# Initial load of x split by column halves, with the PE transposes started per half

A Trainium2 kernel in raw Bass, reviewed for correctness before it was run.

## The reference

~~~python
import jax, jax.numpy as jnp
from jax import lax
import numpy as np
D_MODEL = 2048
BATCH = 1
SEQ = 256
DEPTH = 1
HEAD_DIM = 128
EPS = 1e-6
GDN_HEADS = 8
GDN_WIDTH = GDN_HEADS * HEAD_DIM
GDN_CONV = 4
GDN_CHUNK = 64
SWA_GROUPS = ((128, 1), (512, 4), (2048, 16))
SWA_HEADS_PER_GROUP = 4
SWA_HEADS = SWA_HEADS_PER_GROUP * len(SWA_GROUPS)
SWA_WIDTH = SWA_HEADS * HEAD_DIM
SWA_OUT_WIDTH = SWA_HEADS_PER_GROUP * HEAD_DIM
SWA_BLOCK = 128
ROPE_THETA = 10000.0
NEG_INF = -1e30
D_FF = 4 * D_MODEL
IN_SIZES = (3 * GDN_WIDTH, GDN_WIDTH, GDN_HEADS, GDN_HEADS, 3 * SWA_WIDTH, D_MODEL, D_MODEL)
IN_COLS = sum(IN_SIZES)
kernel_name = "hybrid_gdn_dilated_swa_block"
def _rmsnorm(x, w):
    x32 = x.astype(jnp.float32)
    y = x32 * lax.rsqrt(jnp.mean(jnp.square(x32), axis=-1, keepdims=True) + EPS)
    return (y * w.astype(jnp.float32)).astype(x.dtype)
def _l2norm(x):
    x32 = x.astype(jnp.float32)
    return x32 * lax.rsqrt(jnp.sum(jnp.square(x32), axis=-1, keepdims=True) + EPS)
def _split_cols(t):
    points, acc = [], 0
    for sz in IN_SIZES[:-1]:
        acc += sz
        points.append(acc)
    return jnp.split(t, points, axis=-1)
def _causal_conv(x, w):
    c = x.shape[-1]
    return lax.conv_general_dilated(
        x, w[:, None, :].astype(x.dtype), window_strides=(1,),
        padding=((GDN_CONV - 1, 0),), dimension_numbers=("NWC", "WIO", "NWC"),
        feature_group_count=c)
def _rope(x, positions):
    half = HEAD_DIM // 2
    inv_freq = ROPE_THETA ** (-jnp.arange(half, dtype=jnp.float32) / half)
    ang = positions.astype(jnp.float32)[..., None] * inv_freq
    cos = jnp.concatenate([jnp.cos(ang), jnp.cos(ang)], -1)[:, :, None, :]
    sin = jnp.concatenate([jnp.sin(ang), jnp.sin(ang)], -1)[:, :, None, :]
    x32 = x.astype(jnp.float32)
    rot = jnp.concatenate([-x32[..., half:], x32[..., :half]], -1)
    return (x32 * cos + rot * sin).astype(x.dtype)
def _gdn_chunked(q, k, v, g, beta):
    b, s, h, d = q.shape
    n = s // GDN_CHUNK
    def chunks(t):
        t = t.reshape((b, n, GDN_CHUNK, h) + t.shape[3:])
        return jnp.moveaxis(t, 3, 1)
    q, k, v, g, beta = (chunks(t) for t in (q, k, v, g, beta))
    G = jnp.cumsum(g, axis=-1)
    idx = jnp.arange(GDN_CHUNK)
    incl = idx[:, None] >= idx[None, :]
    strict = idx[:, None] > idx[None, :]
    diff = G[..., :, None] - G[..., None, :]
    decay = jnp.where(incl, jnp.exp(jnp.where(incl, diff, 0.0)), 0.0)
    k_beta = k * beta[..., None]
    a_kk = jnp.where(strict, jnp.einsum("bhnid,bhnjd->bhnij", k_beta, k) * decay, 0.0)
    eye = jnp.eye(GDN_CHUNK, dtype=q.dtype)
    rhs = jnp.concatenate([v * beta[..., None], k_beta * jnp.exp(G)[..., None]], axis=-1)
    sol = lax.linalg.triangular_solve(eye + a_kk, rhs, left_side=True, lower=True,
                                      unit_diagonal=True)
    u, w = sol[..., :d], sol[..., d:]
    a_qk = jnp.where(incl, jnp.einsum("bhnid,bhnjd->bhnij", q, k) * decay, 0.0)
    q_dec = q * jnp.exp(G)[..., None]
    g_last = G[..., -1]
    k_dec = k * jnp.exp(g_last[..., None] - G)[..., None]
    def step(state, inp):
        u_c, w_c, qd_c, aqk_c, kd_c, gl_c = inp
        v_new = u_c - jnp.einsum("bhcd,bhde->bhce", w_c, state)
        o_c = (jnp.einsum("bhcd,bhde->bhce", qd_c, state)
               + jnp.einsum("bhij,bhje->bhie", aqk_c, v_new))
        state = (state * jnp.exp(gl_c)[..., None, None]
                 + jnp.einsum("bhcd,bhce->bhde", kd_c, v_new))
        return state, o_c
    xs = tuple(jnp.moveaxis(t, 2, 0) for t in (u, w, q_dec, a_qk, k_dec, g_last))
    state0 = jnp.zeros((b, h, d, v.shape[-1]), q.dtype)
    _, o = lax.scan(step, state0, xs)
    o = jnp.moveaxis(o, 0, 2)
    return jnp.moveaxis(o, 1, 3).reshape(b, s, h, -1)
def _gdn_branch(qkv, z, a, bta, conv_w, a_log, dt_bias, norm_w):
    b, s, _ = qkv.shape
    qkv = jax.nn.silu(_causal_conv(qkv, conv_w))
    q, k, v = jnp.split(qkv, 3, axis=-1)
    q = _l2norm(q.reshape(b, s, GDN_HEADS, HEAD_DIM)) * (HEAD_DIM ** -0.5)
    k = _l2norm(k.reshape(b, s, GDN_HEADS, HEAD_DIM))
    v = v.reshape(b, s, GDN_HEADS, HEAD_DIM).astype(jnp.float32)
    beta = jax.nn.sigmoid(bta.astype(jnp.float32))
    g = -jnp.exp(a_log.astype(jnp.float32)) * jax.nn.softplus(
        a.astype(jnp.float32) + dt_bias.astype(jnp.float32))
    o = _gdn_chunked(q, k, v, g, beta)
    o = o * lax.rsqrt(jnp.mean(jnp.square(o), axis=-1, keepdims=True) + EPS)
    zh = z.reshape(b, s, GDN_HEADS, HEAD_DIM).astype(jnp.float32)
    o = o * norm_w.astype(jnp.float32) * jax.nn.silu(zh)
    return o.reshape(b, s, GDN_WIDTH).astype(qkv.dtype)
def _dilated_window_attention(q, k, v, n_back, dil):
    b, s, h, dh = q.shape
    L = s // dil
    nb = -(-L // SWA_BLOCK)
    Lp = nb * SWA_BLOCK
    def by_residue(t):
        t = t.reshape(b, L, dil, h, dh).transpose(0, 2, 1, 3, 4)
        t = jnp.pad(t, ((0, 0), (0, 0), (0, Lp - L), (0, 0), (0, 0)))
        return t.reshape(b, dil, nb, SWA_BLOCK, h, dh)
    def with_prev(t):
        prev = jnp.pad(t, ((0, 0), (0, 0), (1, 0), (0, 0), (0, 0), (0, 0)))[:, :, :-1]
        return jnp.concatenate([prev, t], axis=3)
    qb = by_residue(q)
    kk = with_prev(by_residue(k))
    vv = with_prev(by_residue(v))
    qi = jnp.arange(SWA_BLOCK)[:, None] + SWA_BLOCK
    kj = jnp.arange(2 * SWA_BLOCK)[None, :]
    dist = qi - kj
    blk = jnp.arange(nb)[:, None, None]
    valid = (dist >= 0) & (dist <= n_back) & ((blk - 1) * SWA_BLOCK + kj >= 0)
    scores = jnp.einsum("bdnqhc,bdnkhc->bdnhqk", qb, kk).astype(jnp.float32) * (HEAD_DIM ** -0.5)
    scores = jnp.where(valid[:, None], scores, NEG_INF)
    lse = jax.nn.logsumexp(scores, axis=-1)
    p = jnp.exp(scores - lse[..., None])
    o = jnp.einsum("bdnhqk,bdnkhc->bdnqhc", p.astype(v.dtype), vv)
    o = o.reshape(b, dil, Lp, h, dh)[:, :, :L].transpose(0, 2, 1, 3, 4).reshape(b, s, h, dh)
    lse = lse.transpose(0, 1, 2, 4, 3).reshape(b, dil, Lp, h)[:, :, :L]
    lse = lse.transpose(0, 2, 1, 3).reshape(b, s, h)
    return o, lse
def _swa_branch(qkv, positions, q_norm_w, k_norm_w):
    b, s, _ = qkv.shape
    q, k, v = jnp.split(qkv, 3, axis=-1)
    q = _rope(_rmsnorm(q.reshape(b, s, SWA_HEADS, HEAD_DIM), q_norm_w), positions)
    k = _rope(_rmsnorm(k.reshape(b, s, SWA_HEADS, HEAD_DIM), k_norm_w), positions)
    v = v.reshape(b, s, SWA_HEADS, HEAD_DIM)
    outs, lses = [], []
    for gi, (window, dil) in enumerate(SWA_GROUPS):
        hs = slice(gi * SWA_HEADS_PER_GROUP, (gi + 1) * SWA_HEADS_PER_GROUP)
        o, lse = _dilated_window_attention(q[:, :, hs], k[:, :, hs], v[:, :, hs], window // dil, dil)
        outs.append(o.astype(jnp.float32))
        lses.append(lse)
    wts = jax.nn.softmax(jnp.stack(lses), axis=0)
    o = jnp.sum(jnp.stack(outs) * wts[..., None], axis=0)
    return o.reshape(b, s, SWA_OUT_WIDTH).astype(qkv.dtype)
def setup_inputs(seed: int = 0) -> dict:
    key = jax.random.key(seed)
    ks = jax.random.split(key, 18)
    f32 = jnp.float32
    x = jax.random.normal(ks[0], (BATCH, SEQ, D_MODEL), f32)
    positions = jnp.broadcast_to(jnp.arange(SEQ, dtype=jnp.int32)[None, :], (BATCH, SEQ))
    ln1_w = 1.0 + 0.02 * jax.random.normal(ks[1], (DEPTH, D_MODEL), f32)
    w_in = jax.random.normal(ks[2], (DEPTH, D_MODEL, IN_COLS), f32) * D_MODEL ** -0.5
    gdn_conv_w = jax.random.normal(ks[3], (DEPTH, GDN_CONV, 3 * GDN_WIDTH), f32) * 0.5
    gdn_a_log = jnp.log(jax.random.uniform(ks[4], (DEPTH, GDN_HEADS), f32, 1.0, 16.0))
    dt = jnp.exp(jax.random.uniform(ks[5], (DEPTH, GDN_HEADS), f32, np.log(1e-3), np.log(1e-1)))
    gdn_dt_bias = dt + jnp.log(-jnp.expm1(-dt))
    gdn_norm_w = 1.0 + 0.02 * jax.random.normal(ks[6], (DEPTH, HEAD_DIM), f32)
    w_gdn_proj = jax.random.normal(ks[7], (DEPTH, GDN_WIDTH, D_MODEL), f32) * GDN_WIDTH ** -0.5
    swa_q_norm_w = 1.0 + 0.02 * jax.random.normal(ks[8], (DEPTH, HEAD_DIM), f32)
    swa_k_norm_w = 1.0 + 0.02 * jax.random.normal(ks[9], (DEPTH, HEAD_DIM), f32)
    w_swa_proj = jax.random.normal(ks[10], (DEPTH, SWA_OUT_WIDTH, D_MODEL), f32) * SWA_OUT_WIDTH ** -0.5
    w_out = jax.random.normal(ks[11], (DEPTH, D_MODEL, D_MODEL), f32) * D_MODEL ** -0.5
    ln2_w = 1.0 + 0.02 * jax.random.normal(ks[12], (DEPTH, D_MODEL), f32)
    w_ff1 = jax.random.normal(ks[13], (DEPTH, D_MODEL, D_FF), f32) * D_MODEL ** -0.5
    w_ff2 = jax.random.normal(ks[14], (DEPTH, D_FF, D_MODEL), f32) * D_FF ** -0.5
    return {"x": x, "positions": positions, "ln1_w": ln1_w, "w_in": w_in,
            "gdn_conv_w": gdn_conv_w, "gdn_a_log": gdn_a_log, "gdn_dt_bias": gdn_dt_bias,
            "gdn_norm_w": gdn_norm_w, "w_gdn_proj": w_gdn_proj,
            "swa_q_norm_w": swa_q_norm_w, "swa_k_norm_w": swa_k_norm_w,
            "w_swa_proj": w_swa_proj, "w_out": w_out, "ln2_w": ln2_w,
            "w_ff1": w_ff1, "w_ff2": w_ff2}
def reference(x, positions, ln1_w, w_in, gdn_conv_w, gdn_a_log, gdn_dt_bias, gdn_norm_w,
              w_gdn_proj, swa_q_norm_w, swa_k_norm_w, w_swa_proj, w_out, ln2_w, w_ff1, w_ff2):
    for l in range(DEPTH):
        h = _rmsnorm(x, ln1_w[l])
        proj = jnp.einsum("bsd,de->bse", h, w_in[l])
        gdn_qkv, gdn_z, gdn_a, gdn_b, swa_qkv, gate_a, gate_b = _split_cols(proj)
        o_a = _gdn_branch(gdn_qkv, gdn_z, gdn_a, gdn_b, gdn_conv_w[l], gdn_a_log[l],
                          gdn_dt_bias[l], gdn_norm_w[l])
        o_b = _swa_branch(swa_qkv, positions, swa_q_norm_w[l], swa_k_norm_w[l])
        y_a = jnp.einsum("bse,ed->bsd", o_a, w_gdn_proj[l])
        y_b = jnp.einsum("bse,ed->bsd", o_b, w_swa_proj[l])
        mixed = jax.nn.sigmoid(gate_a) * y_a + jax.nn.sigmoid(gate_b) * y_b
        x = x + jnp.einsum("bsd,de->bse", mixed, w_out[l])
        h = _rmsnorm(x, ln2_w[l])
        u = jax.nn.relu(jnp.einsum("bsd,df->bsf", h, w_ff1[l]))
        x = x + jnp.einsum("bsf,fd->bsd", jnp.square(u), w_ff2[l])
    return x
_drawn_inputs = setup_inputs
def setup_inputs(seed=0):
    import zlib
    import numpy as np
    out = dict(_drawn_inputs(seed))
    spreads = {}
    factors = {'ln1_w': 4.594,
     'gdn_norm_w': 8.0,
     'swa_q_norm_w': 8.0,
     'swa_k_norm_w': 8.0,
     'ln2_w': 13.141}
    for name, (base, spread) in spreads.items():
        noise = np.random.default_rng([zlib.crc32(name.encode()), seed]).standard_normal(out[name].shape)
        drawn = base * np.exp(spread * noise) if base else spread * noise
        out[name] = __import__('jax').numpy.asarray(drawn.astype(out[name].dtype))
    for name, factor in factors.items():
        out[name] = (out[name] * factor).astype(out[name].dtype)
    return out
~~~

## The kernel before

This version passed the check below.

Parts that the change does not touch are left out, as marked.

~~~python
import math
from contextlib import ExitStack
import concourse.bass as bass
import numpy as np
from concourse import mybir
F32 = mybir.dt.float32
F32R = mybir.dt.float32r
I32 = mybir.dt.int32
ALU = mybir.AluOpType
ACT = mybir.ActivationFunctionType
AX_X = mybir.AxisListType.X
P = 128
TT = 2
D = 2048
KC = D // P
N = 512
EPS = 1e-6
HG = 8
GW = HG * P
CONV = 4
DILS = (1, 4, 16)
NG = len(DILS)
HS = 4
WINDOW = 128
SW = NG * HS * P
FF = 4 * D
SCALE = P ** -0.5
NEG = -1e30
SIG_MIN = -44.0
TWO_PI_PARTS = (6.28125, 0.0019350051879882812, 3.0199159819e-07)
COL_GDN = 0
COL_Z = 3 * GW
COL_AB = COL_Z + GW
COL_SWA = COL_AB + 2 * HG
COL_GA = COL_SWA + 3 * SW
COL_GB = COL_GA + D
BASE = 1152
RAW = 4
PIECES = 4
FIRST_SPLITS = {3: (0, 1), 7: (2,), 11: (3,)}
LEVELS = 6
EVENTS = """x_ready w_rows w_bcast w_head pos_ready w_ab ident_made ones_made tri_made res_made swa_mask_made
    gdn_mask_made pad_made rows_turned cols_made res_product res_mask x_turned x_split_hi x_split_lo
    x_square sincos table ab_hi ab_split a_sq a_ss a_ln a_rs a_t1 a_t2 a_t12 a_newton a_roped a_turned a_stored
    ab_done g_sums g_exps b_turned b_xc b_conv b_clamp b_sig b_silu b_sq b_ss b_nl b_rn b_out b_z w_q
    w_scores w_masked w_max w_nm w_exp w_pturned w_pt w_pv w_rs w_o n_load n_rg n_rb n_kv n_rows n_rk
    n_kd n_rv n_diff n_min n_decay n_kk n_lt0 n_LT n_aq0 n_aq n_Ls n_P n_Pc n_TU n_T n_U n_u n_w n_vn
    n_wT n_S n_o0 n_Sc n_ws n_qs n_vn1 n_qe n_o1 n_oc n_sq n_nss n_nl n_nr n_on n_out d_turned d_hi d_lo
    m_mixed x_back e_turned e_hi e_lo e_square u_squared u_turned u_hi u_lo stored c_gate angles ab_act
    ab_vec g_vec n_init""".split()
def build_block(nc, x, positions, inv_freq, ln1_w, w_in, conv_w, a_log, dt_bias, gdn_norm_w, w_gdn_proj,
                q_norm_w, k_norm_w, w_swa_proj, w_out, ln2_w, w_ff1, w_ff2, out):
    ctx = ExitStack()
    with ctx:
        KB = 1024
        def sb(name, shape, dt, at):
            return nc.alloc_sbuf_tensor_at(name, shape, dt, offset=int(at * KB) + BASE)
        raw = sb("raw", [P, RAW, 4, N], F32, 0)
        hi = sb("hi", [P, PIECES, 2, N], F32R, 32)
        lo = sb("lo", [P, PIECES, 2, N], F32R, 48)
        st_hi = sb("st_hi", [P, KC, TT * P], F32R, 64)
        st_lo = sb("st_lo", [P, KC, TT * P], F32R, 80)
        ident = sb("ident", [P, P], F32, 96)
        ones = sb("ones", [P, P], F32, 96.5)
        tri = sb("tri", [P, P], F32, 97)
        lncol = sb("lncol", [P, 2 * KC], F32, 97.5)
        convcol = sb("convcol", [P, CONV * 3 * HG], F32, 97.75)
        gnw = sb("gnw", [P, P], F32, 98.25)
        small = sb("small", [P, 256], F32, 98.75)
        ab_s = sb("ab_s", [P, TT, 2 * HG], F32, 99.75)
        gdn_qkv = sb("gdn_qkv", [P, 3, HG, TT * P], F32, 100)
        zs = sb("zs", [P, TT, HG, P], F32, 124)
        swa_mask = sb("swa_mask", [P, NG, 2, P], F32, 132)
        o_b = sb("o_b", [P, TT, HS * P], F32, 140)
        swa_qk = sb("swa_qk", [P, 2, NG * HS, TT * P], F32, 144)
        swa_v = sb("swa_v", [P, TT, SW], F32, 168)
        x_tok = sb("x_tok", [P, TT, D], F32, 100)
        x_scr = sb("x_scr", [P, D], F32, 116)
        rows = sb("rows", [P, 2, P], F32, 124)
        bc = sb("bc", [P, 2, P], F32, 125)
        ab_raw = sb("ab_raw", [P, KC, 2 * HG], F32, 126)
        ab_whi = sb("ab_whi", [P, KC, 2 * HG], F32R, 127)
        ab_wlo = sb("ab_wlo", [P, KC, 2 * HG], F32R, 128)
        pos_i = sb("pos_i", [P, TT], I32, 129)
        arg = sb("arg", [P, 2, TT, P // 2], F32, 129.25)
        turns = sb("turns", [P, 2, TT, P // 2], F32, 130.25)
        invf = sb("invf", [P, P // 2], F32, 131.25)
        res_ind = sb("res_ind", [16, NG, P], F32, 200.5)
        xs = sb("xs", [P, TT, HS, P], F32, 180)
        sq = sb("sq", [P, TT, HS, P], F32, 184)
        t1 = sb("t1", [P, TT, HS, P], F32, 188)
        t2 = sb("t2", [P, TT, HS, P], F32, 192)
        rope_c = sb("rope_c", [P, 2, TT, P], F32, 196)
        rope_s = sb("rope_s", [P, 2, TT, P], F32, 198)
        stage = sb("stage", [P, TT, N], F32, 180)
        xc = sb("xc", [P, HS, TT * P + CONV], F32, 184)
        y2 = [sb("y_even", [P, HS, TT * P], F32, 188.25), sb("y_odd", [P, HS, TT * P], F32, 206.5)]
        e2 = [sb("e_even", [P, HS, TT * P], F32, 192.25), sb("e_odd", [P, HS, TT * P], F32, 210.5)]
        qc = sb("qc", [P, NG, TT * P], F32, 196.25)
        sc = sb("sc", [P, NG * TT * P], F32, 199.25)
        pt = sb("pt", [P, NG * TT * P], F32, 202.25)
        gates = sb("gates", [P, 2, 4, TT, N], F32, 144)
        o_a = sb("o_a", [P, TT, HG, P], F32, 132)
        lmask = sb("lmask", [P, LEVELS + 1, P], F32, 203)
        kqv = sb("kqv", [P, 3, 4 * P], F32, 176)
        LT = sb("LT", [P, 4, P], F32, 182)
        aq = sb("aq", [P, 4, P], F32, 184)
        Ls = sb("Ls", [P, 2, 4, P], F32, 186)
        Pm = sb("Pm", [P, 4, P], F32, 190)
        Tm = sb("Tm", [P, 4, P], F32, 192)
        Um = sb("Um", [P, 4, P], F32, 194)
        rv = sb("rv", [P, 4, P], F32, 196)
        rk = sb("rk", [P, 4, P], F32, 198)
        kd = sb("kd", [P, 4, P], F32, 200)
        state = sb("state", [P, 2, P], F32, 202)
        mix_hi = sb("mix_hi", [P, KC, TT * P], F32R, 100)
        mix_lo = sb("mix_lo", [P, KC, TT * P], F32R, 116)
        mixed = sb("mixed", [P, TT, N], F32, 140)
        part_b = sb("part_b", [P, 4, TT, N], F32, 198)
        oa_hi = sb("oa_hi", [P, HG, TT * P], F32R, 176)
        oa_lo = sb("oa_lo", [P, HG, TT * P], F32R, 184)
        ob_hi = sb("ob_hi", [P, HS, TT * P], F32R, 214.75)
        ob_lo = sb("ob_lo", [P, HS, TT * P], F32R, 218.75)
        x1 = sb("x1", [P, TT, D], F32, 144)
        x_scr2 = sb("x_scr2", [P, D], F32, 192)
        u_hi = sb("u_hi", [P, FF // 2 // P, TT * P], F32R, 100)
        u_lo = sb("u_lo", [P, FF // 2 // P, TT * P], F32R, 160)
        us = sb("us", [P, TT, N], F32, 192)
        uq = sb("uq", [P, TT, N], F32, 196)
        acc = ctx.enter_context(nc.psum_tensor("acc", [P, TT, N], F32))
        wk = ctx.enter_context(nc.psum_tensor("wk", [P, 6, N], F32))
        tb = wk[:, 0:2, :]
        tbv = tb.rearrange("p a (b t) -> p (a b) t", t=TT * P)
        def col(a, n):
            return small[:, a:a + n]
        ssx, lnx, rstd1 = col(0, 2), col(2, 2), col(4, 2)
        ss8, ln8, rs8 = col(8, 8), col(16, 8), col(24, 8)
        mx, nm, sm, rsm = col(32, 2), col(34, 2), col(36, 2), col(38, 2)
        posf = col(40, 2)
        alog_c, dt_c, ea_c = col(48, 8), col(56, 8), col(64, 8)
        beta, gg, Gc, kds, eG, beG, tmpa, tmpb, tmpc = (col(72 + 16 * n, 16) for n in range(9))
        nss, nln, nrs = col(216, 4), col(220, 4), col(224, 4)
        nt8 = col(234, 8)
        ssx2, lnx2, rstd2 = col(228, 2), col(230, 2), col(232, 2)
        def sem(name):
            return ctx.enter_context(nc.semaphore(name))
        landed = [sem(f"landed{i}") for i in range(RAW)]
        hi_ready, lo_ready = sem("hi_ready"), sem("lo_ready")
        piece_used = sem("piece_used")
        acc0_done = sem("acc0_done")
        acc_free = sem("acc_free")
        ev = {n: sem(n) for n in EVENTS}
        def wview(w):
            return w.rearrange("(k p) n -> p k n", p=P)
        w_in_v, w_a_v, w_b_v, w_o_v = wview(w_in), wview(w_gdn_proj), wview(w_swa_proj), wview(w_out)
        w_1_v, w_2_v = wview(w_ff1), wview(w_ff2)
        x_v = x.rearrange("(t p) d -> p t d", p=P)
        out_v = out.rearrange("(t p) d -> p t d", p=P)
        QA, QB, QC, QD = 0, 9, 17, 25
        QE = QD + 3
        QF0 = QE + 4
        QG0 = QF0 + 8
        QF1, QG1 = QG0 + 8, QG0 + 16
        Q_END = QG1 + 8
        GA_, GB_, GC_, GD_ = 0, 9, 17, 25
        GE = GD_ + 8
        GF0 = GE + 4
        GG0 = GF0 + 8
        GF1, GG1 = GG0 + 4, GG0 + 12
        def span(start, n):
            return slice(start, start + n) if isinstance(start, int) else bass.ds(start, n)
        def bcast(ap, axis, shape):
            return ap.unsqueeze(axis).to_broadcast(shape)
        block = ctx.enter_context(nc.Block())
        @block.sync
        def _(sp):
            def tile(q, j, w, k, c, first=False):
                if not first:
                    sp.wait_ge(lo_ready, 8 * q + 2 * j - 6)
                sp.dma_start(raw[:, j % RAW], w[:, k:k + 4, bass.ds(c, N)]).then_inc(landed[j % RAW], 16)
            def quad(q, w, k, c, first=False):
                for j in range(4):
                    tile(q, j, w, k + 4 * j, c, first)
            sp.dma_start(rows[0:KC, 0, :], ln1_w.rearrange("(k p) -> k p", p=P)).then_inc(ev["w_rows"], 16)
            sp.dma_start(rows[KC:2 * KC, 0, :], ln2_w.rearrange("(k p) -> k p", p=P)).then_inc(ev["w_rows"], 16)
            sp.dma_start(rows[0:96, 1, :], conv_w.rearrange("j (b p) -> (j b) p", p=P)).then_inc(ev["w_rows"], 16)
            for t in range(TT):
                sp.dma_start(x_tok[:, t], x_v[:, t]).then_inc(ev["x_ready"], 16)
            quad(0, w_in_v, 0, COL_SWA, first=True)
            quad(1, w_in_v, 0, COL_SWA + SW)
            with sp.Fori(1, 3) as i:
                quad(2 * i, w_in_v, 0, COL_SWA + N * i)
                quad(2 * i + 1, w_in_v, 0, COL_SWA + SW + N * i)
            with sp.Fori(0, 3) as i:
                quad(QA + 6 + i, w_in_v, 0, COL_SWA + 2 * SW + N * i)
            with sp.Fori(0, 8) as i:
                quad(QB + i, w_in_v, 0, COL_GDN + N * i)
            with sp.Fori(0, 4) as i:
                quad(QC + 2 * i, w_in_v, 0, COL_GA + N * i)
                quad(QC + 2 * i + 1, w_in_v, 0, COL_GB + N * i)
            for cg in range(4):
                tile(QD, cg, w_b_v, 0, N * cg)
            for cg in range(4):
                for j in range(2):
                    tile(QD, 4 + 2 * cg + j, w_a_v, 4 * j, N * cg)
            quad(QE, w_o_v, 0, 0)
            sp.wait_ge(ev["m_mixed"], 4)
            sp.dma_start(x1[:], x_v).then_inc(ev["x_back"], 16)
            with sp.Fori(1, 4) as i:
                quad(QE + i, w_o_v, 0, N * i)
            for half, (qf, qg) in enumerate(((QF0, QG0), (QF1, QG1))):
                with sp.Fori(0, 8) as i:
                    quad(qf + i, w_1_v, 0, FF // 2 * half + N * i)
                with sp.Fori(0, 4) as i:
                    quad(qg + 2 * i, w_2_v, 32 * half, N * i)
                    quad(qg + 2 * i + 1, w_2_v, 32 * half + 16, N * i)
        @block.gpsimd
        def _(pool):
            def select(out_, pattern, base, cm, op, fill, after, done):
                pool.wait_ge(*after)
                pool.affine_select(out=out_, in_=out_, compare_op=op, fill=fill, base=base, pattern=pattern,
                                   channel_multiplier=cm).then_inc(done, 1)
            pool.memset(ident[:], 0.0).then_inc(ev["ident_made"], 1)
            pool.memset(ones[:], 1.0).then_inc(ev["ones_made"], 1)
            pool.memset(tri[:], 1.0).then_inc(ev["tri_made"], 1)
            pool.memset(res_ind[:], 0.0).then_inc(ev["res_made"], 1)
            select(ident[:], [[-1, P]], 0, 1, ALU.not_equal, 1.0, (ev["ident_made"], 1), ev["ident_made"])
            select(tri[:], [[1, P]], 0, -1, ALU.is_ge, 0.0, (ev["tri_made"], 1), ev["tri_made"])
            for g, dil in enumerate(DILS):
                v = res_ind[0:dil, g, :].rearrange("r (m q) -> r m q", q=dil)
                select(v, [[0, P // dil], [1, dil]], 0, -1, ALU.not_equal, 1.0, (ev["res_made"], 1 + g), ev["res_made"])
            pool.wait_ge(ev["res_mask"], 1)
            v = swa_mask[:, :, 1, :]
            select(v, [[0, NG], [-1, P]], 0, 1, ALU.is_ge, NEG, (ev["res_mask"], 1), ev["swa_mask_made"])
            for g, dil in enumerate(DILS):
                if WINDOW * dil < TT * P - 1:
                    select(swa_mask[:, g, 0, :], [[1, P]], WINDOW * dil - P, -1, ALU.is_ge, NEG,
                           (ev["swa_mask_made"], 1), ev["swa_mask_made"])
            pool.wait_ge(ev["w_pt"], 2 * HS)
            pool.wait_ge(ev["w_pv"], 2 * HS)
            pool.memset(lmask[:], 0.0).then_inc(ev["gdn_mask_made"], 1)
            made = 1
            for l in range(LEVELS + 1):
                h = 1 << l
                nb = P // (2 * h)
                v = lmask[:, l, :].rearrange("p (b two c) -> p b two c", two=2, c=h)[:, :, 1, :]
                pool.wait_ge(ev["gdn_mask_made"], made)
                pool.memset(v, 1.0).then_inc(ev["gdn_mask_made"], 1)
                select(v, [[-2 * h, nb], [0, h]], 0, 1, ALU.is_ge, 0.0, (ev["gdn_mask_made"], made + 1),
                       ev["gdn_mask_made"])
                select(v, [[2 * h, nb], [0, h]], h - 1, -1, ALU.is_ge, 0.0, (ev["gdn_mask_made"], made + 2),
                       ev["gdn_mask_made"])
                made += 3
            pool.wait_ge(ev["gdn_mask_made"], made)
            with pool.Fori(0, 4) as i:
                pool.wait_ge(ev["n_LT"], i + 1)
                pool.wait_ge(ev["n_init"], 4 * i + 4)
                for l in range(LEVELS):
                    if l >= 2:
                        pool.wait_ge(ev["n_P"], 6 * i + l - 1)
                    pool.tensor_tensor(Ls[:, l % 2], LT[:], bcast(lmask[:, l + 1, :], 1, [P, 4, P]),
                                       ALU.mult).then_inc(ev["n_Ls"], 1)
        @block.tensor
        def _(pe):
            def group(q, g, n, sth, stl, i0=0, k0=0, mid={}, after={}):
                place = 0
                for pair in range(n // 2):
                    for t in range(TT):
                        for m in (2 * pair, 2 * pair + 1):
                            i = i0 + m
                            if t == 0:
                                pe.wait_ge(lo_ready, 8 * q + i + 1)
                            if m == 0:
                                pe.wait_ge(acc_free, 2 * g + 1 + t)
                            for kk in range(2):
                                for a, (w, v) in enumerate(((sth, hi), (stl, hi), (sth, lo))):
                                    last = pe.matmul(acc[:, t], w[:, k0 + 2 * m + kk, P * t:P * t + P],
                                                     v[:, i % PIECES, kk, :], start=m == 0 and kk == 0 and a == 0,
                                                     stop=m == n - 1 and kk == 1 and a == 2)
                            if t == 1:
                                last.then_inc(piece_used, 1)
                            elif m == n - 1:
                                last.then_inc(acc0_done, 1)
                            steps = after if place % 2 else mid
                            if place // 2 in steps:
                                steps[place // 2]()
                            place += 1
            def turn(src, dst, done):
                for b in range(4):
                    for t in range(TT):
                        last = pe.transpose(dst[:, b, P * t:P * t + P], src(t, b), ident[:])
                last.then_inc(done, 1)
            pe.wait_ge(ev["ident_made"], 2)
            pe.wait_ge(ev["w_rows"], 48)
            pe.transpose(wk[:, 4, 0:2 * KC], rows[0:2 * KC, 0, :], ident[0:2 * KC, 0:2 * KC])
            pe.transpose(wk[:, 4, P:P + 96], rows[0:96, 1, :], ident[0:96, 0:96]).then_inc(ev["rows_turned"], 1)
            pe.wait_ge(ev["res_made"], 1 + NG)
            for g, dil in enumerate(DILS):
                last = pe.matmul(wk[:, 5, P * g:P * g + P], res_ind[0:dil, g, :], res_ind[0:dil, g, :],
                                 start=True, stop=True)
            last.then_inc(ev["res_product"], 1)
            pe.wait_ge(ev["x_ready"], 32)
            for n, at in enumerate((0, 2, 4, 0)):
                if n == 2:
                    pe.wait_ge(ev["cols_made"], 2)
                    pe.wait_ge(ev["res_mask"], 1)
                if n == 3:
                    pe.wait_ge(ev["x_split_lo"], 4)
                dst = wk[:, at:at + 2, :].rearrange("p a (b t) -> p (a b) t", t=TT * P)
                turn(lambda t, b: x_tok[:, t, N * n + P * b:N * n + P * b + P], dst, ev["x_turned"])
            pe.sem_inc(piece_used, PIECES)
            pe.sem_inc(acc_free, TT)
            pe.wait_ge(ev["x_split_lo"], 4)
            def x_chunks(n):
                return lambda: pe.wait_ge(ev["x_split_lo"], n)
            def a_turn(n):
                def step():
                    pe.wait_ge(ev["a_roped"], n + 1)
                    if n:
                        pe.wait_ge(ev["a_stored"], n)
                    turn(lambda t, b: t1[:, t, b, :], tbv, ev["a_turned"])
                return step
            for g in range(9):
                if g == 0:
                    after = {1: x_chunks(8), 3: x_chunks(12), 5: x_chunks(16)}
                else:
                    after = {3: a_turn(g - 1)} if g <= 6 else {}
                group(g, g, 8, st_hi, st_lo, after=after)
            def b_turn(n):
                def step():
                    pe.wait_ge(acc_free, 2 * (GB_ + n) + 4)
                    if n == 0:
                        pe.wait_ge(ev["a_stored"], 6)
                    elif n == 1:
                        pe.wait_ge(ev["b_xc"], 1)
                    elif n <= 5:
                        pe.wait_ge(ev["b_nl"], n - 1)
                    turn(lambda t, b: stage[:, t, P * b:P * b + P], tbv, ev["b_turned"])
                return step
            def b_ss(n):
                def step():
                    pe.wait_ge(ev["b_xc"], n + 2)
                    pe.wait_ge(ev["b_sq"], n + 1)
                    for a in range(2):
                        squares = e2[n % 2][:, 2 * a:2 * a + 2, :].rearrange("p b t -> p (b t)")
                        last = pe.matmul(tb[:, a, :], ones[:], squares, start=True, stop=True)
                    last.then_inc(ev["b_ss"], 1)
                return step
            def w_sc(h, t):
                n = 2 * h + t
                def step():
                    pe.wait_ge(ev["w_q"], h + 1)
                    if n:
                        pe.wait_ge(ev["w_pt"], n)
                    nk = (t + 1) * P
                    for g in range(NG):
                        last = pe.matmul(wk[:, 2 + g * nk // N, g * nk % N:g * nk % N + nk], qc[:, g, P * t:P * t + P],
                                         swa_qk[:, 1, HS * g + h, 0:nk], start=True, stop=True)
                    last.then_inc(ev["w_scores"], 1)
                return step
            def w_ptr(h, t):
                n = 2 * h + t
                def step():
                    pe.wait_ge(ev["w_exp"], n + 1)
                    for b in range(NG * (t + 1)):
                        last = pe.transpose(wk[:, 2 + b // 4, P * (b % 4):P * (b % 4) + P], sc[:, P * b:P * b + P],
                                            ident[:])
                    last.then_inc(ev["w_pturned"], 1)
                return step
            def w_pv(h, t):
                n = 2 * h + t
                def step():
                    pe.wait_ge(ev["w_pt"], n + 1)
                    if n:
                        pe.wait_ge(ev["w_o"], n)
                    for g in range(NG):
                        for kt in range(t + 1):
                            b = g * (t + 1) + kt
                            at = P * (HS * g + h)
                            last = pe.matmul(wk[:, 4, 0:P], pt[:, P * b:P * b + P], swa_v[:, kt, at:at + P],
                                             start=b == 0, stop=b == NG * (t + 1) - 1)
                    last.then_inc(ev["w_pv"], 1)
                return step
            pe.wait_ge(ev["ab_split"], 1)
            for t in range(TT):
                for k in range(KC):
                    for a, (w, v) in enumerate(((st_hi, ab_whi), (st_lo, ab_whi), (st_hi, ab_wlo))):
                        last = pe.matmul(wk[:, 5, 2 * HG * t:2 * HG * t + 2 * HG], w[:, k, P * t:P * t + P],
                                         v[:, k, :], start=k == 0 and a == 0, stop=k == KC - 1 and a == 2)
            last.then_inc(ev["ab_done"], 1)
            def ob_turn():
                pe.wait_ge(ev["w_o"], 2 * HS)
                pe.wait_ge(ev["b_xc"], 6)
                turn(lambda t, b: o_b[:, t, P * b:P * b + P], tbv, ev["d_turned"])
            def g_sums():
                pe.wait_ge(ev["ab_vec"], 7)
                pe.matmul(wk[:, 5, 0:16], tri[:], gg, start=True, stop=True)
                pe.matmul(wk[:, 5, 16:32], ones[:], gg, start=True, stop=True).then_inc(ev["g_sums"], 1)
            for gi in range(8):
                h = gi // 2
                t = gi % 2
                after = {0: w_sc(h, t), 3: w_ptr(h, t), 5: w_pv(h, t)}
                if gi == 7:
                    after[6] = ob_turn
                if gi == 1:
                    after[7] = g_sums
                if 1 <= gi <= 6:
                    after[1] = b_turn(gi - 1)
                if 2 <= gi <= 5:
                    after[4] = b_ss(gi - 2)
                group(QB + gi, GB_ + gi, 8, st_hi, st_lo, after=after)
            W = [wk[:, 2 + n, :] for n in range(4)]
            def blk(ap, b):
                return ap[:, P * b:P * b + P]
            def gdn_steps(i):
                def turn_kv():
                    pe.wait_ge(ev["n_load"], i + 1)
                    pe.wait_ge(ev["n_rb"], i + 1)
                    for b in range(4):
                        pe.transpose(blk(W[0], b), blk(kqv[:, 1, :], b), ident[:])
                    for b in range(4):
                        last = pe.transpose(blk(W[1], b), blk(kqv[:, 2, :], b), ident[:])
                    last.then_inc(ev["n_kv"], 1)
                    pe.matmul(W[2], ones[:], Tm[:].rearrange("p b t -> p (b t)"), start=True, stop=True)
                    pe.matmul(W[3], ones[:], Um[:].rearrange("p b t -> p (b t)"), start=True, stop=True)\
                        .then_inc(ev["n_rows"], 1)
                def products():
                    pe.wait_ge(ev["n_rv"], i + 1)
                    for b in range(4):
                        pe.matmul(blk(W[0], b), blk(kqv[:, 1, :], b), blk(kqv[:, 1, :], b), start=True, stop=True)
                    for b in range(4):
                        last = pe.matmul(blk(W[1], b), blk(kqv[:, 1, :], b), blk(kqv[:, 0, :], b), start=True,
                                         stop=True)
                    last.then_inc(ev["n_kk"], 1)
                def level_a(l):
                    def step():
                        pe.wait_ge(ev["n_Ls"], 6 * i + l + 1)
                        if l:
                            pe.wait_ge(ev["n_T"], 5 * i + l)
                        else:
                            pe.wait_ge(ev["n_init"], 4 * i + 4)
                        for b in range(4):
                            last = pe.matmul(blk(W[0], b), Ls[:, l % 2, b, :], Tm[:, b, :], start=True, stop=True)
                        last.then_inc(ev["n_P"], 1)
                    return step
                def level_b(l):
                    h = 2 << l
                    def half(ap, which):
                        return ap.rearrange("p (n two c) -> p n two c", two=2, c=h)[:, :, which, :]
                    def step():
                        pe.wait_ge(ev["n_Pc"], 6 * i + l + 1)
                        if l:
                            pe.wait_ge(ev["n_U"], 6 * i + l)
                        else:
                            pe.wait_ge(ev["n_aq0"], i + 1)
                        if l < LEVELS - 1:
                            for b in range(4):
                                pe.matmul(W[1][:, 64 * b:64 * b + 64], Um[:, b, :], half(Pm[:, b, :], 0),
                                          start=True, stop=True)
                        for b in range(4):
                            last = pe.matmul(W[2][:, 64 * b:64 * b + 64], Pm[:, b, :], half(Um[:, b, :], 1),
                                             start=True, stop=True)
                        last.then_inc(ev["n_TU"], 1)
                    return step
                def solve():
                    pe.wait_ge(ev["n_U"], 6 * i + 6)
                    for b in range(4):
                        last = pe.matmul(blk(W[0], b), Um[:, b, :], rv[:, b, :], start=True, stop=True)
                    last.then_inc(ev["n_u"], 1)
                    for h in range(2):
                        last = pe.matmul(blk(W[1], h), rk[:, 2 * h + 1, :], Um[:, 2 * h + 1, :], start=True, stop=True)
                    last.then_inc(ev["n_w"], 1)
                def first_chunk():
                    pe.wait_ge(ev["n_vn"], i + 1)
                    for h in range(2):
                        last = pe.matmul(blk(W[2], h), kd[:, 2 * h, :], Pm[:, 2 * h, :], start=True, stop=True)
                    last.then_inc(ev["n_S"], 1)
                    for h in range(2):
                        last = pe.matmul(blk(W[3], 2 * h), aq[:, 2 * h, :], Pm[:, 2 * h, :], start=True, stop=True)
                    last.then_inc(ev["n_o0"], 1)
                def with_state():
                    pe.wait_ge(ev["n_wT"], i + 1)
                    pe.wait_ge(ev["n_Sc"], i + 1)
                    for h in range(2):
                        last = pe.matmul(blk(W[0], h), Tm[:, h, :], state[:, h, :], start=True, stop=True)
                    last.then_inc(ev["n_ws"], 1)
                    for h in range(2):
                        last = pe.matmul(blk(W[1], h), blk(kqv[:, 0, :], 2 * h + 1), state[:, h, :], start=True,
                                         stop=True)
                    last.then_inc(ev["n_qs"], 1)
                def second_chunk():
                    pe.wait_ge(ev["n_vn1"], i + 1)
                    for h in range(2):
                        last = pe.matmul(blk(W[3], 2 * h + 1), aq[:, 2 * h + 1, :], Pm[:, 2 * h + 1, :], start=True,
                                         stop=True)
                    last.then_inc(ev["n_o1"], 1)
                mid = {7 + l: level_a(l) for l in range(LEVELS)} | {13: solve, 14: first_chunk, 15: with_state}
                after = {7 + l: level_b(l) for l in range(LEVELS)} | {2: turn_kv, 4: products, 15: second_chunk}
                return [({m - 8 * n: f for m, f in mid.items() if m // 8 == n},
                         {m - 8 * n: f for m, f in after.items() if m // 8 == n}) for n in range(2)]
            with pe.Fori(0, 4) as i:
                for n, (mid, after) in enumerate(gdn_steps(i)):
                    group(QC + n + 2 * i, GC_ + n + 2 * i, 8, st_hi, st_lo, mid=mid, after=after)
            def oa_turn():
# ... lines 505 to 561 left out
        def _(act):
# ... lines 563 to 615 left out
            def x_sum(t):
                def step():
                    f(x_scr[:], x_tok[:, t], ACT.Square, (ev["x_square"], t) if t else None, ev["x_square"],
                      accum_out=ssx[:, t:t + 1])
                return step
# ... lines 621 to 834 left out
            for half, (qf, qg, gf, gg_) in enumerate(((QF0, QG0, GF0, GG0), (QF1, QG1, GF1, GG1))):
# ... lines 836 to 846 left out
                else:
                    def store(g, tiles=slice(0, TT), banks=TT):
                        act.wait_ge(acc_free, 2 * (gg_ + g) + TT + banks)
                        act.dma_start(out_v[:, tiles, span(N * g, N)], x1[:, tiles, span(N * g, N)])\
# ... lines 851 to 854 left out
                    for t in range(TT):
                        store(3, slice(t, t + 1), t + 1)
                    act.wait_ge(ev["stored"], 16 * (3 + TT))
        @block.vector
        def _(dve):
# ... lines 860 to 919 left out
            def tables():
                dve.wait_ge(ev["sincos"], 1)
                dve.wait_ge(ev["w_bcast"], 32)
                for w in range(2):
                    for half in range(2):
                        a = slice(64 * half, 64 * half + 64)
                        other = slice(64 - 64 * half, 128 - 64 * half)
                        dve.tensor_tensor(rope_c[:, w, :, a], arg[:, 1], bcast(bc[:, w, a], 1, [P, TT, 64]),
                                          ALU.mult).then_inc(ev["table"], 1)
# ... lines 929 to 1117 left out
            def gdn_steps(i):
                def cols(ap):
                    return bcast(ap[:, bass.ds(4 * i, 4)], 2, [P, 4, P])
                def rows_in():
                    dve.wait_ge(ev["w_pv"], 2 * HS)
                    tt_(Tm[:], bcast(tri[:], 1, [P, 4, P]), cols(gg), ALU.mult, (ev["g_vec"], 3), ev["n_rg"])
                    tt_(Um[:], bcast(ident[:], 1, [P, 4, P]), cols(beta), ALU.mult, None, ev["n_rb"])
                def w(n):
                    return wk[:, 2 + n, :].rearrange("p (b t) -> p b t", t=P)
                def factors():
                    tt_(rk[:], w(0), cols(beG), ALU.mult, (ev["n_kv"], i + 1), ev["n_rk"])
                    tt_(kd[:], w(0), cols(kds), ALU.mult, (ev["g_exps"], 2), ev["n_kd"])
                    tt_(rv[:], w(1), cols(beta), ALU.mult, None, ev["n_rv"])
                    tt_(Pm[:], w(2), cols(Gc), ALU.subtract, (ev["n_rows"], i + 1), ev["n_diff"])
                    ts_(Pm[:], Pm[:], 0.0, None, ALU.min, None, (ev["n_diff"], i + 1), ev["n_min"])
                def system():
# ... lines 1134 to 1228 left out
            def x_lo(g):
# ... lines 1230 to 1236 left out
                return step
            def add(q, g, n, cols):
                def first():
                    dve.wait_ge(ev["x_back"], 16)
                    dve.wait_ge(acc0_done, g + 1)
                    dve.tensor_tensor(x1[:, 0, cols], acc[:, 0], x1[:, 0, cols], ALU.add).then_inc(acc_free, 1)
                def second():
                    dve.wait_ge(piece_used, 8 * q + n + PIECES)
                    dve.tensor_tensor(x1[:, 1, cols], acc[:, 1], x1[:, 1, cols], ALU.add).then_inc(acc_free, 1)
                return first, second
            for g in range(4):
# ... lines 1248 to 1272 left out
def kernel(**inputs):
# ... lines 1274 to 1288 left out
    args = [nc.dram_tensor(n, a.shape, mybir.dt.from_np(a.dtype), kind="ExternalInput").ap()
            for n, a in arrays.items()]
    out = nc.dram_tensor("out_x", (TT * P, D), F32, kind="ExternalOutput").ap()
# ... lines 1292 to 1295 left out
~~~

## The change

The change loads `x` into `x_tok` as two column halves covering both token tiles, instead of one DMA per token tile. The first two transpose rounds touch only columns 0 to 1023, so PE can start them once the first half is in. It takes up the second half at round 2. The transposes and the splitting of `x` then overlap the tail of the load, and the first projection group can start sooner.

~~~diff
--- before.py
+++ after.py
@@ -183,10 +183,11 @@
                     tile(q, j, w, k + 4 * j, c, first)
             sp.dma_start(rows[0:KC, 0, :], ln1_w.rearrange("(k p) -> k p", p=P)).then_inc(ev["w_rows"], 16)
             sp.dma_start(rows[KC:2 * KC, 0, :], ln2_w.rearrange("(k p) -> k p", p=P)).then_inc(ev["w_rows"], 16)
             sp.dma_start(rows[0:96, 1, :], conv_w.rearrange("j (b p) -> (j b) p", p=P)).then_inc(ev["w_rows"], 16)
-            for t in range(TT):
-                sp.dma_start(x_tok[:, t], x_v[:, t]).then_inc(ev["x_ready"], 16)
+            for half in range(2):
+                cols = slice(D // 2 * half, D // 2 * half + D // 2)
+                sp.dma_start(x_tok[:, :, cols], x_v[:, :, cols]).then_inc(ev["x_ready"], 16)
             quad(0, w_in_v, 0, COL_SWA, first=True)
             quad(1, w_in_v, 0, COL_SWA + SW)
             with sp.Fori(1, 3) as i:
                 quad(2 * i, w_in_v, 0, COL_SWA + N * i)
@@ -298,10 +299,10 @@
             for g, dil in enumerate(DILS):
                 last = pe.matmul(wk[:, 5, P * g:P * g + P], res_ind[0:dil, g, :], res_ind[0:dil, g, :],
                                  start=True, stop=True)
             last.then_inc(ev["res_product"], 1)
-            pe.wait_ge(ev["x_ready"], 32)
             for n, at in enumerate((0, 2, 4, 0)):
+                pe.wait_ge(ev["x_ready"], 16 * (n // 2 + 1))
                 if n == 2:
                     pe.wait_ge(ev["cols_made"], 2)
                     pe.wait_ge(ev["res_mask"], 1)
                 if n == 3:
~~~

## The check

The check is the build for the chip, then a run in the instruction-level simulator with its race detector on. The run must end, and the outputs must be finite and agree with the reference within bounds. The ways it can end:

A. it passes
B. a data race: two accesses to the same memory (SBUF, PSUM or DRAM) that nothing orders, a PSUM bank conflict among them
C. a semaphore race: a wait that different increments can meet, or an increment or clear that is not ordered with a wait and can change what the wait sees
D. deadlock or hang: instructions wait on each other for ever, whether the build finds the cycle, the simulator stops, or the run times out
E. NaN or inf turns up in an output or on the way
F. wrong values: finite, but they differ from the reference by more than the check allows
G. a read of memory that was never written or still holds another tile's data, or an access out of bounds
H. the build refuses the kernel: no space, an operand or instruction that the hardware rules do not allow, or a check of the builder such as low-precision accumulation
I. the chip stops the program with an error

## The review, before the run

**Shapes and indices.** `cols` is 0:1024, then 1024:2048. `x_tok[:, :, cols]` and `x_v[:, :, cols]` are both [128, 2, 1024] fp32, with partitions in dim 0 and contiguous 4 KiB runs. Together the two DMAs write all of `x_tok` once. Round `n` reads columns `N * n + P * b` to `N * n + P * b + P` for both `t`. Rounds 0 and 1 therefore stay in half 0, and rounds 2 and 3 in half 1. The expression `16 * (n // 2 + 1)` gives 16, 16, 32, 32, so each threshold names the intended half. The index arithmetic is safe.

**Counts and deadlock.** `x_ready` gets 16 + 16 = 32, and the largest wait is 32. Both DMAs are issued by SP without any wait before them. No wait can starve.

**PSUM.** Rounds 0 and 1 write `wk` banks 0-1 and 2-3. The earlier row transposes use bank 4 and the residue products use bank 5. Round 2 still waits for `cols_made` and `res_mask`, and round 3 still waits for `x_split_lo` 4 before reusing banks 0-1. Starting rounds 0 and 1 earlier meets no other user of those banks in the code shown.

**The semaphore `x_ready`.** This place deserves the least trust. SP issues both halves back to back, each with `.then_inc(ev["x_ready"], 16)`, and nothing between them waits for the first. Both are in flight when PE executes `pe.wait_ge(ev["x_ready"], 16)`.

The old code waited only for 32, the sum of both DMAs, so completion order did not matter. The new wait for 16 needs the increments to come from the first DMA in particular, and nothing enforces that.

The Trainium skill's "DMA: Bandwidth & Descriptors" says a DMA's 16 increments are posted by up to 16 engines that finish independently. It adds that completion is not FIFO per issuing engine, and that two in-flight DMAs sharing a semaphore can satisfy an intermediate threshold early. For example, suppose twelve engines finish half 0 and four of those also finish half 1. The count is then 12 + 4 = 16 while four engines still owe half-0 data. PE would transpose stale or unwritten columns of `x_tok`. Issuing both from `sp` does not order their completions.

The other visible DMA semaphores avoid this. `w_rows` is waited at its full 48. `landed[j % RAW]` is one semaphore per raw slot, and reissue is gated by `lo_ready`. The final `stored` wait takes the full `16 * (3 + TT)`. The new wait for 16 is the only visible one that picks one of two concurrent DMAs out of a shared counter. A race detector that checks which increments can satisfy a wait should reject it at round 0. Two semaphores, one per half, would close it.

**Second reader of `x_tok`.** ACT's `x_sum` squares `x_tok[:, t]`, all 2048 columns, so it now needs both halves. Its first trip passes `None` as its wait, so its order against the loads comes from something earlier in the ACT stream. Before the change any `x_turned` value implied `x_ready` 32. Now only `x_turned` 3 or more does. If `x_sum(0)` runs after only the first or second turn, it races with the second DMA. The call place is not shown, so this stays open as a data-race risk. The PE wait is reached before it, because any `x_turned` increment follows that wait.

**Numerics and dtypes.** Values, transposes and splits are unchanged. In a run where half 0 lands first, the results equal the earlier version's. A plain value comparison would probably pass, so the fault is one of ordering.

**Remaining doubt.** The simulator might treat DMAs on one queue as completing in order, and then the wait would be accepted. It might instead report the unprotected read of `x_tok` as a data race.

Chances: A 15%, B 14%, C 66%, D 1%, E 1%, F 1%, G 1%, H 1%, I 0%.

Forecast: C.

## The result

The version failed with a semaphore race.

~~~text
SemaphoreRace: PE (I-823) waits for semaphore $109 x_ready >= 16, which can be met by SP (I-129) (incremented it to 16) and also by SP (I-130) (incremented it to 32): on hardware the wait may pass after either.
~~~

## The repair

A later version passed the same check. Against the failing version:

~~~diff
--- before.py
+++ after.py
@@ -33,19 +33,19 @@
 COL_AB = COL_Z + GW
 COL_SWA = COL_AB + 2 * HG
 COL_GA = COL_SWA + 3 * SW
 COL_GB = COL_GA + D
 BASE = 1152
 RAW = 4
 PIECES = 4
 FIRST_SPLITS = {3: (0, 1), 7: (2,), 11: (3,)}
 LEVELS = 6
-EVENTS = """x_ready w_rows w_bcast w_head pos_ready w_ab ident_made ones_made tri_made res_made swa_mask_made
+EVENTS = """x_left x_right w_rows w_bcast w_head pos_ready w_ab ident_made ones_made tri_made res_made swa_mask_made
     gdn_mask_made pad_made rows_turned cols_made res_product res_mask x_turned x_split_hi x_split_lo
     x_square sincos table ab_hi ab_split a_sq a_ss a_ln a_rs a_t1 a_t2 a_t12 a_newton a_roped a_turned a_stored
     ab_done g_sums g_exps b_turned b_xc b_conv b_clamp b_sig b_silu b_sq b_ss b_nl b_rn b_out b_z w_q
     w_scores w_masked w_max w_nm w_exp w_pturned w_pt w_pv w_rs w_o n_load n_rg n_rb n_kv n_rows n_rk
     n_kd n_rv n_diff n_min n_decay n_kk n_lt0 n_LT n_aq0 n_aq n_Ls n_P n_Pc n_TU n_T n_U n_u n_w n_vn
     n_wT n_S n_o0 n_Sc n_ws n_qs n_vn1 n_qe n_o1 n_oc n_sq n_nss n_nl n_nr n_on n_out d_turned d_hi d_lo
     m_mixed x_back e_turned e_hi e_lo e_square u_squared u_turned u_hi u_lo stored c_gate angles ab_act
     ab_vec g_vec n_init""".split()
 def build_block(nc, x, positions, inv_freq, ln1_w, w_in, conv_w, a_log, dt_bias, gdn_norm_w, w_gdn_proj,
@@ -178,21 +178,20 @@
                 if not first:
                     sp.wait_ge(lo_ready, 8 * q + 2 * j - 6)
                 sp.dma_start(raw[:, j % RAW], w[:, k:k + 4, bass.ds(c, N)]).then_inc(landed[j % RAW], 16)
             def quad(q, w, k, c, first=False):
                 for j in range(4):
                     tile(q, j, w, k + 4 * j, c, first)
             sp.dma_start(rows[0:KC, 0, :], ln1_w.rearrange("(k p) -> k p", p=P)).then_inc(ev["w_rows"], 16)
             sp.dma_start(rows[KC:2 * KC, 0, :], ln2_w.rearrange("(k p) -> k p", p=P)).then_inc(ev["w_rows"], 16)
             sp.dma_start(rows[0:96, 1, :], conv_w.rearrange("j (b p) -> (j b) p", p=P)).then_inc(ev["w_rows"], 16)
-            for half in range(2):
-                cols = slice(D // 2 * half, D // 2 * half + D // 2)
-                sp.dma_start(x_tok[:, :, cols], x_v[:, :, cols]).then_inc(ev["x_ready"], 16)
+            sp.dma_start(x_tok[:, :, 0:D // 2], x_v[:, :, 0:D // 2]).then_inc(ev["x_left"], 16)
+            sp.dma_start(x_tok[:, :, D // 2:D], x_v[:, :, D // 2:D]).then_inc(ev["x_right"], 16)
             quad(0, w_in_v, 0, COL_SWA, first=True)
             quad(1, w_in_v, 0, COL_SWA + SW)
             with sp.Fori(1, 3) as i:
                 quad(2 * i, w_in_v, 0, COL_SWA + N * i)
                 quad(2 * i + 1, w_in_v, 0, COL_SWA + SW + N * i)
             with sp.Fori(0, 3) as i:
                 quad(QA + 6 + i, w_in_v, 0, COL_SWA + 2 * SW + N * i)
             with sp.Fori(0, 8) as i:
                 quad(QB + i, w_in_v, 0, COL_GDN + N * i)
@@ -295,19 +294,19 @@
             pe.wait_ge(ev["w_rows"], 48)
             pe.transpose(wk[:, 4, 0:2 * KC], rows[0:2 * KC, 0, :], ident[0:2 * KC, 0:2 * KC])
             pe.transpose(wk[:, 4, P:P + 96], rows[0:96, 1, :], ident[0:96, 0:96]).then_inc(ev["rows_turned"], 1)
             pe.wait_ge(ev["res_made"], 1 + NG)
             for g, dil in enumerate(DILS):
                 last = pe.matmul(wk[:, 5, P * g:P * g + P], res_ind[0:dil, g, :], res_ind[0:dil, g, :],
                                  start=True, stop=True)
             last.then_inc(ev["res_product"], 1)
             for n, at in enumerate((0, 2, 4, 0)):
-                pe.wait_ge(ev["x_ready"], 16 * (n // 2 + 1))
+                pe.wait_ge(ev["x_left" if n < 2 else "x_right"], 16)
                 if n == 2:
                     pe.wait_ge(ev["cols_made"], 2)
                     pe.wait_ge(ev["res_mask"], 1)
                 if n == 3:
                     pe.wait_ge(ev["x_split_lo"], 4)
                 dst = wk[:, at:at + 2, :].rearrange("p a (b t) -> p (a b) t", t=TT * P)
                 turn(lambda t, b: x_tok[:, t, N * n + P * b:N * n + P * b + P], dst, ev["x_turned"])
             pe.sem_inc(piece_used, PIECES)
             pe.sem_inc(acc_free, TT)
~~~

## Why

**The fault.** Two DMAs share one counter, and a consumer waits for the count of only one of them. SP issues both halves with `sp.dma_start(x_tok[:, :, cols], x_v[:, :, cols]).then_inc(ev["x_ready"], 16)`. There is no wait between the two trips, so both can be in flight together. PE then runs `pe.wait_ge(ev["x_ready"], 16 * (n // 2 + 1))`, which gives 16, 16, 32, 32 over the four rounds.

The wait for 32 is sound, because it is the sum of both increments. The wait for 16 is not. It is meant to say that columns 0 to 1023 are in. The counter only says that 16 units have arrived, and either DMA can supply them.

The tool's message states this. In the code shown, `x_ready` is raised only by the two trips of that loop. I-129 "incremented it to 16" and I-130 "incremented it to 32", which in SP's program order are half 0 and half 1. The tool does not take issue order as completion order. In that model, if I-130 finishes first, its 16 already satisfy the wait. The Trainium skill's page "DMA: Bandwidth & Descriptors" adds that up to 16 separate engines, which finish independently, supply the units. A mixture such as 12 units from half 0 and 4 from half 1 would therefore also pass.

The PE transposes of rounds 0 and 1 read only columns 0 to 1023 of `x_tok`. A wait met partly by units of half 1 does not order those reads after the whole load of half 0.

The version before used the same shared semaphore safely. It waited once, `pe.wait_ge(ev["x_ready"], 32)`, before any round, and 32 needs both DMAs in whatever order they end. Cutting the load by columns did no harm in itself; the partial threshold did.

**The repair.** `x_ready` is replaced in `EVENTS` by `x_left` and `x_right`. The two `dma_start` lines raise one of these each, and PE waits with `pe.wait_ge(ev["x_left" if n < 2 else "x_right"], 16)`. Each semaphore now has a single producer, and 16 is its full count, so the wait can be met only by the DMA whose bytes the round reads. Rounds 2 and 3 wait for `x_right`; PE has by then already waited for `x_left`.

This is a cure, since the missing order is now really there, and the early start on the first half is kept. The name change, the two increments and the wait belong together. Writing the loop out as two lines only gives each DMA its own semaphore name, and the slices are the same as before. The repaired version passed the same check.

The repair touches no ACT line. The passing run therefore also shows that ACT's read of `x_tok[:, t]` in `x_sum` needs no further wait under this check.

Going back to a single wait for 32 before the loop, with the column halves kept, should also remove the ambiguity, at the price of the overlap; not run.

**What is not settled.** Rounds 0 and 1 both wait for 16, and the message does not say which of them I-823 is. The message is the only result printed, so what values the failing version would have produced is not shown.

## On a chip

Yes, it could do harm: PE could pass the wait while part of columns 0 to 1023 is still on its way, transpose stale bytes of `x_tok` and carry wrong values into the projection without any error. This rests on the skill page "DMA: Bandwidth & Descriptors", which reports stale reads on trn2 when two DMAs in flight shared one semaphore. This kernel was not run on a chip.

## The review in hindsight

The review was right in both cause and letter. The deciding step was comparing the old threshold with the new one: the sum of both DMAs is indifferent to order, while "The new wait for 16 needs the increments to come from the first DMA in particular, and nothing enforces that." It then closed the tempting excuse that both DMAs are issued from `sp`, and it named the cure that was later made, "Two semaphores, one per half, would close it."

It kept a doubt that the simulator might take DMAs of one queue as finishing in order. The message settles that against the excuse.

Its second suspicion, that ACT's `x_sum` might read a half not yet loaded, was left open because the call place is not printed. The repair leaves ACT as it was and passes, so that order comes from lines left out.

## What to carry to other kernels

When a load is split so that a consumer can start on the first part, look at every wait below the full total of a shared DMA semaphore. Such a wait names a count, not a transfer, and any DMA in flight on that semaphore can supply units towards it, even when one engine issued them all. Give each part that is waited for separately its own semaphore, or wait for the full sum.
